# A change to a kernel

A Trainium2 kernel in Tile. Each change is traced through the code before it is run; then its result is given, and at the end why.

## The inputs

From the reference program:

~~~python
D_MODEL = 1024
BATCH = 1
SEQ = 256
DEPTH = 1
POOL_WINDOWS = (2, 4, 8, 16)
POOL_GROUPS = 4
POOL_GC = 64
POOL_W = POOL_GROUPS * POOL_GC
M_HEADS = 4
M_DH = 64
M_W = M_HEADS * M_DH
M_CONV = 4
M_CHUNK = 128
A_HEADS = 8
A_DH = 64
A_W = A_HEADS * A_DH
MOBA_BLOCK = 256
MOBA_TOPK = 3
Q_BLOCK = 128
MIX_W = POOL_W + M_W + A_W
OFF_MQK = POOL_W
OFF_MV = OFF_MQK + 2 * M_W
OFF_MO = OFF_MV + M_W
OFF_MI = OFF_MO + M_W
OFF_MF = OFF_MI + M_HEADS
OFF_A = OFF_MF + M_HEADS
IN_W = OFF_A + 3 * A_W
D_FF = 2816
FFN_CONV = 3
EPS = 1e-6
kernel_name = 'hybrid_pool_mlstm_moba_convffn'
_drawn_inputs = setup_inputs
def setup_inputs(seed: int = 0) -> dict:
    key = jax.random.key(seed)
    ks = jax.random.split(key, 18)
    nrm = jax.random.normal
    f32 = jnp.float32
    return {
        'x': nrm(ks[0], (BATCH, SEQ, D_MODEL), f32),
        'ln1_g': 1.0 + 0.02 * nrm(ks[1], (DEPTH, D_MODEL), f32),
        'w_in': nrm(ks[2], (DEPTH, D_MODEL, IN_W), f32) * D_MODEL ** -0.5,
        'pool_w': nrm(ks[3], (DEPTH, POOL_GROUPS, POOL_GC, POOL_GC), f32) * POOL_GC ** -0.5,
        'pool_scale': 1.0 + 0.1 * nrm(ks[4], (DEPTH, POOL_W), f32),
        'm_conv': nrm(ks[5], (DEPTH, M_CONV, 2 * M_W), f32) * M_CONV ** -0.5,
        'm_b_i': 0.1 * nrm(ks[6], (DEPTH, M_HEADS), f32),
        'm_b_f': jnp.linspace(3.0, 6.0, M_HEADS, dtype=f32)[None, :] + 0.01 * nrm(ks[7], (DEPTH, M_HEADS), f32),
        'm_norm_g': 1.0 + 0.02 * nrm(ks[8], (DEPTH, M_W), f32),
        'a_q_g': 1.0 + 0.02 * nrm(ks[9], (DEPTH, A_DH), f32),
        'a_k_g': 1.0 + 0.02 * nrm(ks[10], (DEPTH, A_DH), f32),
        'w_out': nrm(ks[11], (DEPTH, MIX_W, D_MODEL), f32) * MIX_W ** -0.5,
        'ln2_g': 1.0 + 0.02 * nrm(ks[12], (DEPTH, D_MODEL), f32),
        'w_up': nrm(ks[13], (DEPTH, D_MODEL, 2 * D_FF), f32) * D_MODEL ** -0.5,
        'ffn_conv': nrm(ks[14], (DEPTH, FFN_CONV, 2 * D_FF), f32) * FFN_CONV ** -0.5,
        'w_down': nrm(ks[15], (DEPTH, D_FF, D_MODEL), f32) * D_FF ** -0.5,
    }
def setup_inputs(seed=0):
    import zlib
    import numpy as np
    out = dict(_drawn_inputs(seed))
    spreads = {}
    factors = {'ln1_g': 3.854,
     'm_b_i': 195.212,
     'm_norm_g': 29.081,
     'a_q_g': 8.0,
     'a_k_g': 8.0,
     'ln2_g': 4.284}
    for name, (base, spread) in spreads.items():
        noise = np.random.default_rng([zlib.crc32(name.encode()), seed]).standard_normal(out[name].shape)
        drawn = base * np.exp(spread * noise) if base else spread * noise
        out[name] = __import__('jax').numpy.asarray(drawn.astype(out[name].dtype))
    for name, factor in factors.items():
        out[name] = (out[name] * factor).astype(out[name].dtype)
    return out
~~~

## The kernel

This version passes the check below. Parts that the changes do not touch are left out, as marked.

~~~python
from contextlib import ExitStack
import numpy as np
import concourse.bass as bass
import concourse.tile as tile
from concourse import mybir
from concourse._compat import with_exitstack
F32 = mybir.dt.float32
F32R = mybir.dt.float32r
BF16 = mybir.dt.bfloat16
AF = mybir.ActivationFunctionType
ALU = mybir.AluOpType
AX = mybir.AxisListType
P = 128
S = 256
D = 1024
KT = D // P
NT = S // P
# ... lines 18 to 21 left out
WIN = (2, 4, 8, 16)
# ... lines 23 to 35 left out
PLACE = {
# ... lines 37 to 41 left out
    7): 3.064854, ("sa", 1): 3.1, ("of", 0, 5): 3.25, ("of", 1, 5): 3.3, ("hi", 1, 0): 3.4, ("of", 0, 6): 3.45,
    ("lo", 1, 0): 3.5, ("hi", 1, 1): 3.55, ("lo", 1, 1): 3.6, ("of", 1, 6): 3.65, ("of", 0, 7): 3.7, ("of", 1,
    7): 3.75, ("sa", 2): 3.8, ("sa", 3): 3.85, ("hi", 1, 2): 3.9, ("lo", 1, 2): 3.92, ("h", 3): 3.934091, ("l",
    3): 3.95, ("hi", 1, 3): 4.667, "n1s": 5.06357, "sum": 5.16357, "setup": 5.29657, ("hi", 2, 0): 5.465431,
    "ld": 5.510634, ("lo", 1, 3): 5.56357, "n1g": 6.375886, "n1n": 6.376586, ("lo", 2, 0): 6.442435, ("hi", 2,
    1): 6.443135, ("of", 1): 6.502359, ("vi", 0): 6.667, ("lo", 2, 1): 6.702359, ("hi", 3, 0): 7.751561, ("vi",
    1): 7.8, ("lo", 3, 0): 9.2, ("of", 0): 9.4, "pg": 9.6, "ga": 9.8, "gain": 10.2, "gm": 10.4, "rbt":
    10.465689, "rb": 10.466389, "gs": 10.6, "bm": 10.8, ("hi", 3, 1): 11.2, ("lo", 3, 1): 11.4, ("hi", 4, 0):
    12.6, "br": 12.641628, ("hi", 5, 0): 12.657334, "gc": 12.8, ("hi", 4, 1): 12.891099, ("hi", 5, 1):
    12.891799, ("cz", "mq", 0): 13.25, ("lo", 4, 0): 13.5, ("cz", "mq", 1): 13.667496, "gco": 13.75, ("lo", 5,
    0): 14.5, ("cy", "mq", 0): 16.22563, ("hi", 6, 1): 16.431567, ("cy", "mq", 1): 16.681567, ("hi", 6, 0):
    16.900324, "gce": 17.336131, ("lo", 4, 1): 17.536131, ("ct", "mq", 0): 18.923608, ("lo", 6, 1): 19.123608,
    ("ct", "mq", 1): 19.333, ("lo", 5, 1): 19.356876, ("hi", 7, 0): 19.573608, ("cz", "mk", 0): 19.756439,
    ("hi", 7, 1): 19.974283, ("lo", 6, 0): 20.129047, ("cz", "mk", 1): 20.129747, ("cy", "mk", 0): 20.210096,
    ("cy", "mk", 1): 20.553096, ("ct", "mk", 0): 21.286, ("ct", "mk", 1): 21.429, "sig": 21.571, ("hi", 8, 0):
    21.695816, ("lo", 7, 0): 21.696516, ("si", ("mk", 0)): 21.76009, ("si", ("mq", 0)): 21.857, ("hq", "akA",
    0): 22.557677, ("si", ("mk", 1)): 22.558377, ("si", ("mq", 1)): 22.649106, ("lo", 7, 1): 22.667, ("gg", 1):
    23.363106, "bs": 23.429, ("wt", 3): 23.571, ("wt", 2): 23.714, ("gg", 0): 24.714, ("hq", "aqA", 1):
    24.820418, ("hq", "akA", 1): 24.857, ("plz", 0): 25.071, ("mS", 0): 25.143, ("wt", 0): 25.280511, ("hq",
    "aqA", 0): 25.281211, ("hs", "akA", 0): 25.319364, ("qe", "aqA", 0): 25.338098, ("mS", 1): 25.357, ("hs",
    "akA", 1): 25.429, ("hm", "akA"): 25.5, ("hg", "akA"): 25.571, ("qe", "aqA", 1): 25.740981, ("me", 2):
    25.786, ("me", 0): 25.801288, ("kn", "A"): 25.857, ("ke", "A", 0): 25.929, ("ke", "A", 1): 26.2, ("wt", 1):
    26.4, ("me", 3): 26.539857, ("me", 1): 26.6, ("hi", 10, 0): 26.8, ("plz", 1): 27.671124, ("kT", "A"):
    28.077, ("hi", 8, 1): 28.231, ("ko", "A", 0): 28.308, ("hs", "aqA", 0): 28.385, ("qT", "A"): 28.462, ("hs",
    "aqA", 1): 28.538, ("mN", 0): 28.615, ("qo", "A", 1): 28.692, ("hm", "aqA"): 28.769, ("ko", "A", 1): 28.846,
    ("md", 0): 28.923, ("hg", "aqA"): 29.1, ("lo", 8, 0): 29.2, ("qo", "A", 0): 29.3, ("S", "A", 0): 29.430955,
# ... lines 68 to 101 stand in the diff
PAIRS = {"A": ("akA", "aqA"), "B": ("akB", "aqB"), "V": ("avA", "avB")}
OUT_K = [0, 2, 4, 6]
N_IN = len(IN_UNITS)
N_OUT = len(OUT_K)
N_DOWN = D_FF // 256
U_OUT = N_IN
U_UP = U_OUT + N_OUT
# ... lines 109 to 115 stand in the diff
Q_MC = Q_G2 + KT
Q_PS = Q_MC + 16
Q_GQ = Q_PS + 2
Q_GK = Q_GQ + 1
Q_BI = Q_GK + 1
Q_BF = Q_BI + 1
Q_FC = Q_BF + 1
Q_END = Q_FC + 3 * 2 * NPAIR
@with_exitstack
def kernel_body(
    ctx: ExitStack,
    tc: tile.TileContext,
    x: bass.AP,
    w: bass.AP,
    wg: bass.AP,
    xt: bass.AP,
    params: bass.AP,
    consts: bass.AP,
    out: bass.AP,
):
    nc = tc.nc
    cpool = ctx.enter_context(tc.tile_pool(name="cpool", bufs=1))
    wpool = ctx.enter_context(tc.tile_pool(name="wpool", bufs=3))
    first_half = ExitStack()
    tpool = first_half.enter_context(tc.tile_pool(name="tpool", bufs=2))
# ... lines 141 to 144 left out
    mpool = first_half.enter_context(tc.tile_pool(name="mpool", bufs=1))
    ctx.enter_context(tc.manual_schedule())
    def big(name):
        return tpool.tile([P, D], F32, tag="big", name=name, bufs=3)
    def mid(name, n=S):
        return tpool.tile([P, 384], F32, tag="mid", name=name, bufs=7)[:, :n]
# ... lines 151 to 160 left out
    def load(u, at=None):
# ... lines 162 to 167 left out
        raw = at
        if at is None:
            raw = wpool.tile([P, UMAX], F32, tag="raw", name=f"{('raw', 'sum')[x]}{u}", bufs=RAW_BUFS)
        home[u, x] = at
# ... lines 172 to 180 left out
    def split_hi(u, part, parts):
        if u not in hi_t:
            hi_t[u] = wpool.tile([P, SLOT], F32R, tag="hi", name=f"hi{u}", bufs=HL_BUFS)
        n = unit_cols(u)
        s = slice(part * n // parts, (part + 1) * n // parts)
        nc.scalar.activation(hi_t[u][:, s], raw_t[u][:, s], AF.Copy)
    def split_lo(u, part, parts):
        if u not in lo_t:
            lo_t[u] = wpool.tile([P, SLOT], F32R, tag="lo", name=f"lo{u}", bufs=HL_BUFS)
        n = unit_cols(u)
        s = slice(part * n // parts, (part + 1) * n // parts)
# ... lines 192 to 200 left out
    ones = mpool.tile([P, P], F32, name="ones")
    par = cpool.tile([P, Q_END], F32, name="par")
    con = mpool.tile([P, C_END], F32, name="con")
    nc.gpsimd.memset(ones, 1.0)
    nc.gpsimd.affine_select(ident, ones, [[-1, P]], ALU.is_equal, 0.0, base=0, channel_multiplier=1)
    head = [wpool.tile([P, UMAX], F32, tag="raw", name=f"head{q}", bufs=RAW_BUFS) for q in range(2)]
    g1 = head[0][:, :KT]
    blocks = [head[q][:, KT * (q == 0):KT * (q == 0) + 4 * HB].rearrange("p (k c) -> p k c", c=HB) for q in range(2)]
    def xk(a, b):
        return blocks[a // 4][:, a % 4:a % 4 + b - a, :S]
    def wk(k):
        return blocks[k // 4][:, k % 4, S:]
    raw_t[1] = wpool.tile([P, UMAX], F32, tag="raw", name="raw1", bufs=RAW_BUFS)
    def first_load(p):
        a, b = PARTS[p]
        c = slice(KT * (a > 0) + HB * a, KT + HB * b)
        d = slice(KT * (0 < a < 4) + HB * (a % 4), KT * (a < 4) + HB * (a % 4 + b - a))
        nc.sync.dma_start(head[a // 4][:, d], xt[:, c])
    for p in range(len(PARTS)):
        first_load(p)
    for a in (0, 4):
        c = slice(a * UMAX // KT, (a + 4) * UMAX // KT)
        nc.sync.dma_start(raw_t[1][:, c], wg[:, c])
# ... lines 224 to 230 stand in the diff
    def table(name):
        nc.scalar.preload_act_table_set(name)
    def hi_lo(hi, lo, src):
        nc.scalar.activation(hi, src, AF.Copy)
        nc.vector.tensor_sub(lo, src, hi.bitcast(F32))
    def rsqrt(v, shape, tag):
        r = tpool.tile(shape, F32, tag=f"{tag}r0", name=f"{tag}r0")
        t = tpool.tile(shape, F32, tag=f"{tag}nt", name=f"{tag}nt")
        nc.scalar.activation(t, v, AF.Ln)
        nc.scalar.activation(r, t, AF.Exp, scale=-0.5)
        nc.vector.scalar_tensor_tensor(t, r, -0.5, r, op0=ALU.mult, op1=ALU.mult)
        nc.vector.tensor_mul(t, t, v)
        nc.vector.scalar_tensor_tensor(r, t, 1.5, r, op0=ALU.add, op1=ALU.mult)
        return r
    h_2 = cpool.tile([P, KT, 2, S], F32R, name="h_2")
    h_hi, h_lo = h_2[:, :, 0, :], h_2[:, :, 1, :]
    xn_t, sst = {}, {}
    def norm_square(t, c, parts, tag):
        if c == 0:
            sst[t] = tpool.tile([P, parts], F32, tag=f"ss{parts}", name=f"{tag}ss{t}")
        n = D // parts
        sq = big(f"{tag}sq{t}{c}")
# ... lines 253 to 260 left out
    def norm_apply(t, tag):
        r = rsqrt(sst[t], [P, 1], "row")
        xn = big(f"{tag}xn{t}")
        for c in range(2):
            s = slice(c * 512, c * 512 + 512)
# ... lines 266 to 272 left out
    def norm_transpose(t, tag):
        if t:
            up_t["r", t] = aux([P, 512], f"upr{t}")
        pts = [aux([P, 3, P], f"{tag}pt{t}_{b}") for b in range(3)]
# ... lines 277 to 279 left out
    def norm_evict(t, pts, g, ks=range(KT)):
        for k in [NORM_ORDER[i] for i in ks]:
            dh = h_hi[:, k, t * P:(t + 1) * P]
            dl = h_lo[:, k, t * P:(t + 1) * P]
            pt = pts[k // 3][:, k % 3, :]
            nc.scalar.activation(dh, pt, AF.Copy, scale=g[:, k:k + 1])
            nc.vector.scalar_tensor_tensor(dl, pt, g[:, k:k + 1], dh.bitcast(F32), op0=ALU.mult, op1=ALU.subtract)
# ... lines 287 to 296 left out
    def product_rows(u, dst, t, ks=range(KT)):
        hw, lw = operand(hi_t, u), operand(lo_t, u)
        ts_ = slice(t * P, (t + 1) * P)
        for two in zip(ks[::2], ks[1::2]):
            for k in two:
                nc.tensor.matmul(dst, h_hi[:, k, ts_], hw[:, k, :], start=k == 0, stop=False)
                nc.tensor.matmul(dst, h_lo[:, k, ts_], hw[:, k, :], start=False, stop=False)
            for k in two:
# ... lines 305 to 313 left out
    h_fb = wpool.tile([P, SLOT], F32, tag="hi", name="h_f", bufs=HL_BUFS)
    h_f = h_fb[:, :KT * S].rearrange("p (k c) -> p k c", c=S)
    sq1 = wpool.tile([P, SLOT], F32, tag="lo", name="sq1", bufs=HL_BUFS)[:, :KT * S]
    sqk = sq1.rearrange("p (k c) -> p k c", c=S)
    rb = mpool.tile([P, S], F32, name="rb")
# ... lines 319 to 321 left out
    def first_hi(q):
        ks = slice(*QUARTERS[q])
        nc.scalar.activation(h_hi[:, ks, :], h_f[:, ks, :], AF.Copy)
    def first_lo(q):
        ks = slice(*QUARTERS[q])
# ... lines 327 to 333 left out
    def first_square(q):
        ks = slice(*QUARTERS[q])
# ... lines 336 to 346 left out
    def first_factors():
        r = newton("n1")
        for t in range(NT):
            r_t[t] = r[:, t:t + 1]
            diag = mid(f"diag{t}", P)
# ... lines 352 to 358 left out
    def factors():
        nc.scalar.activation(rb, r_t["b"], AF.Copy)
    pieces = {}
    def put(key, f, *after, at=None):
        place = PLACE.get(key, at)
        if place is None:
            place = max(pieces[a][0] for a in after) + STEP
        for a in after:
            assert pieces[a][0] < place, (key, a)
        pieces[key] = (place, f, after)
    mix_hi = mpool.tile([P, KT, S], F32R, name="mix_hi")
    mix_lo = mpool.tile([P, KT, S], F32R, name="mix_lo")
    mask = mpool.tile([P, S], F32, name="mask")
    mb = mpool.tile([P, 3, 4, P], F32, name="mb")
    gg = mpool.tile([P, 1], F32, name="gg")
    v_aug = mpool.tile([P, NT, 4, 65], F32, name="v_aug")
    gates = mpool.tile([P, NT, 8], F32, name="gates")
    gm = mpool.tile([P, NT, 256], F32, name="gm")
    rows = mpool.tile([4, 2, S], F32, name="rows")
    cols = mpool.tile([P, NT, 8], F32, name="cols")
    av = mpool.tile([P, NT, 512], F32, name="av")
    ps_t, sb = {}, {}
# ... lines 381 to 392 left out
    def bulk_pair(name, t, half):
# ... lines 394 to 399 left out
        dst, ts_ = ps_t[name[0], t], slice(t * P, (t + 1) * P)
# ... lines 401 to 415 left out
            nc.tensor.matmul(ps_t["of", t], h_f[:, k, t * P:(t + 1) * P], wk(k), start=k == 0, stop=k == KT - 1)
    def evict_of(t):
        ps = ps_t["of", t]
        nc.scalar.activation(gates[:, t, 4:8], ps[:, 256:260], AF.Copy, scale=r_t[t])
        nc.scalar.activation(gm[:, t, :], ps[:, :256], AF.Copy, scale=r_t[t])
    def evict_vi(t):
        ps = ps_t["vi", t]
        nc.scalar.activation(gates[:, t, 0:4], ps[:, 256:260], AF.Copy, scale=r_t[t])
        nc.scalar.activation(v_aug[:, t, :, :64], ps[:, :256].rearrange("p (h e) -> p h e", e=64), AF.Copy,
                             scale=r_t[t])
# ... lines 426 to 429 left out
    def conv_y(name, j):
        y = mpool.tile([P, S], F32, name=f"{name}T{j}")
        nc.scalar.activation(y, sb["z", name, j], AF.Copy, scale=pcol(Q_MC + (0 if name == "mq" else 2) + j + 12))
        sb[name, j] = y
# ... lines 434 to 441 left out
    def sigmoids():
# ... lines 443 to 445 left out
        for key in QK:
            sb["sg", key] = mid("sg")
# ... lines 448 to 451 left out
    def gate_gain(t):
        nc.vector.tensor_mul(gm[:, t, :], gm[:, t, :], con[:, C_MN:C_MN + 256])
    def guess(key, v, shape, tag):
# ... lines 455 to 457 left out
        nc.scalar.activation(r, t, AF.Exp, scale=-0.5)
# ... lines 459 to 465 left out
    def head_squares(name, t):
        sq = mid(f"{name}sq{t}")
        nc.scalar.activation(sq, ps_t[name, t], AF.Square, scale=r_t[t])
# ... lines 469 to 479 left out
    def evict_q(name, t):
        q = mid(f"{name}{t}")
        nc.scalar.activation(q, ps_t[name, t], AF.Copy, scale=r_t[t])
# ... lines 483 to 490 left out
    def evict_k(g, t):
        k = mid(f"kn{g}{t}")
# ... lines 493 to 496 left out
    def qk_t(name):
        pt = aux([P, 2, S], f"{name}T")
        for j in range(2):
            for t in range(NT):
                nc.tensor.transpose(pt[:, j, t * P:(t + 1) * P], sb["row", name, t][:, j * P:(j + 1) * P], ident)
        ps_t["T", name] = pt
    def qk_out(name, j):
        y = mpool.tile([P, S], F32, name=f"{name}T{j}")
        nc.scalar.activation(y, ps_t["T", name][:, j, :], AF.Copy, scale=gg if name[1] == "k" else 1.0)
        sb[name, j] = y
    def evict_av(name, t):
        c = 256 * (name == "avB")
        nc.scalar.activation(av[:, t, c:c + 256], ps_t[name, t], AF.Copy, scale=r_t[t])
# ... lines 510 to 517 left out
    def gate_logs():
        fa = mid("fa")[:4, :]
        nc.scalar.activation(fa, ps_t["pg"][:, 1, :], AF.Abs, bias=b_f)
        nc.scalar.activation(fa, fa, AF.Exp, scale=-1.0)
        nc.scalar.activation(fa, fa, AF.Ln, bias=1.0)
        sb["fa"] = fa
    def gate_min():
        sb["mn"] = mid("mn")[:4, :]
        nc.vector.tensor_scalar(sb["mn"], ps_t["pg"][:, 1, :], b_f, 0.0, op0=ALU.add, op1=ALU.min)
    def gate_scans():
        mr = mid("mr", 384)[:4, :]
        nc.vector.tensor_tensor_scan(gc, sb["mn"], sb["fa"], 0.0, op0=ALU.add, op1=ALU.subtract)
        nc.vector.scalar_tensor_tensor(ar, ps_t["pg"][:, 0, :], b_i, gc, op0=ALU.add, op1=ALU.subtract)
        nc.vector.tensor_tensor_scan(mr[:, P:], ar, ar, 0.0, op0=ALU.max, op1=ALU.max)
        nc.vector.tensor_copy(mr[:, :P], mr[:, S:])
        nc.vector.tensor_add(gc, gc, mr[:, P:])
        sb["mr"] = mr
    def spread_max():
        sb["far"] = dpool.tile([3, 4, P], F32, name="far")
        nc.sync.dma_start(sb["far"].rearrange("b h c -> h b c"), sb["mr"].rearrange("h (b c) -> h b c", c=P))
# ... lines 538 to 550 left out
    def gate_cols_exp():
        nc.scalar.activation(cols[:, :, 4:8], ps_t["mcols"][:, :, 4:8], AF.Exp, scale=-1.0)
    def decay(h):
        e = mb[:, :, h, :]
        nc.scalar.activation(e[:, 1:], e[:, 1:], AF.Exp, bias=cols[:, 0, h:h + 1], scale=-1.0)
        nc.scalar.activation(e[:, 0], e[:, 0], AF.Exp, bias=cols[:, 1, h:h + 1], scale=-1.0)
        sb["wt", h] = e
    def mscore_t(j):
# ... lines 559 to 561 left out
        for s, o in ((0, slice(1, 3)), (1, 0)):
            for half in range(2):
                hs = slice(64 * half, 64 * half + 64)
                nc.tensor.matmul(ps_t["mS", 2 * j + half][:, o], k[hs, s * P:(s + 1) * P], q[hs, s * P:],
# ... lines 566 to 579 left out
    def mnum(t):
# ... lines 581 to 586 left out
        hm = mid(f"hm{t}").rearrange("p (h e) -> p h e", e=64)
        nc.vector.tensor_tensor(hm, num, rho.unsqueeze(2).to_broadcast([P, 4, 64]), op=ALU.mult)
        sb["hm", t] = hm
    def mnum_squares(t):
        sq = mid(f"hsq{t}").rearrange("p (h e) -> p h e", e=64)
        nc.scalar.activation(sq, sb["hm", t], AF.Square)
# ... lines 593 to 598 left out
    def mnum_guess(t):
        guess(("hm", t), sb["hv", t], [P, 4], "hm")
    def mnorm(t):
        hm, r = sb["hm", t], newton(("hm", t))
        nc.vector.tensor_tensor(hm, hm, r.unsqueeze(2).to_broadcast([P, 4, 64]), op=ALU.mult)
        hf = hm.rearrange("p h e -> p (h e)")
        nc.vector.tensor_mul(hf, hf, gm[:, t, :])
        sb["hf", t] = hf
    def mout_t(t):
        pt = aux([P, 2, P], f"hmT{t}")
        for j in range(2):
            nc.tensor.transpose(pt[:, j, :], sb["hf", t][:, j * P:(j + 1) * P], ident)
        ps_t["hmT", t] = pt
    def out_hi(dst, key):
        nc.scalar.activation(mix_hi[dst], ps_t[key], AF.Copy)
    def out_lo(dst, key):
        nc.vector.tensor_sub(mix_lo[dst], ps_t[key], mix_hi[dst].bitcast(F32))
    spans = ((0, slice(0, P)), (1, slice(P, 384)))
    def score_t(g, j):
        q, k = sb["aq" + g, j], sb["ak" + g, j]
        pss = [aux([P, 384], f"S{g}{j}{half}") for half in range(2)]
        for o, t in ((slice(0, P), slice(0, P)), (slice(P, 384), slice(P, S))):
            for half in range(2):
                hs = slice(64 * half, 64 * half + 64)
                nc.tensor.matmul(pss[half][:, o], q[hs, t], k[hs, :t.stop], start=True, stop=True)
        ps_t["S", g, j] = pss
    def prob_max(g, j):
        pss, rq = ps_t["S", g, j], sb["rq", g]
        mx = tpool.tile([P, 2, NT], F32, tag="mx", name=f"mx{g}{j}")
        pr = big(f"pr{g}{j}")[:, :768].rearrange("p (h c) -> p h c", c=384)
        sb["pr", g, j] = pr
        for half in range(2):
            for t, s in spans:
                nc.vector.tensor_tensor_reduce(pr[:, half, s], pss[half][:, s], mask[:, P - P * t:], 1.0, 3 * NEG,
                                               op0=ALU.add, op1=ALU.max, accum_out=mx[:, half, t:t + 1])
        for half in range(2):
            nc.vector.scalar_tensor_tensor(mx[:, half, :], mx[:, half, :], -1.0, rq[:, :, 2 * j + half],
                                           op0=ALU.mult, op1=ALU.mult)
        sb["mx", g, j] = mx
    def prob_exp(g, j):
        pr, rq, mx = sb["pr", g, j], sb["rq", g], sb["mx", g, j]
        sm = tpool.tile([P, 2, NT], F32, tag="sm", name=f"sm{g}{j}")
        for half in range(2):
            for t, s in spans:
                nc.scalar.activation(pr[:, half, s], pr[:, half, s], AF.Exp, bias=mx[:, half, t:t + 1],
                                     scale=rq[:, t, 2 * j + half:2 * j + half + 1],
# ... lines 645 to 651 left out
    def prob_div_act(g, j):
        pr, sm = sb["pr", g, j]
        for t, s in spans:
            nc.scalar.activation(pr[:, 0, s], pr[:, 0, s], AF.Copy, scale=sm[:, 0, t:t + 1])
    def probs_t(g, j, half):
        pr = sb["pr", g, j][0]
        pt = aux([P, 384], f"PT{g}{j}{half}")
        for c in range(0, 384, P):
            nc.tensor.transpose(pt[:, c:c + P], pr[:, half, c:c + P], ident)
        ps_t["PT", g, j, half] = pt
    def probs_sb(g, j, half):
        p = mid(f"pts{g}{j}{half}", 384)
        if half:
            nc.vector.tensor_copy(p, ps_t["PT", g, j, half])
        else:
            nc.scalar.activation(p, ps_t["PT", g, j, half], AF.Copy)
        sb["PT", g, j, half] = p
    def attn_t(g, j):
        tix = 2 * (g == "B") + j
        po = aux([P, S], f"O{g}{j}")
        for s in range(2):
            for half in range(2):
                hd = slice((2 * tix + half) * 64, (2 * tix + half) * 64 + 64)
                o, pts = po[64 * half:64 * half + 64, :], sb["PT", g, j, half]
                if s == 0:
                    nc.tensor.matmul(o, av[:, 0, hd], pts[:, :S], start=True, stop=False)
                else:
                    nc.tensor.matmul(o[:, P:], av[:, 1, hd], pts[:, S:], start=False, stop=True)
        ps_t["O", g, j] = po
    def pool_z(j):
        z = mid(f"plz{j}", 16 + S)
        nc.gpsimd.memset(z[:, :16], 0.0)
        nc.vector.tensor_mul(z[:, 16:], ps_t["pool", j], rb)
        low, high = WIN[2 * j], WIN[2 * j + 1]
        cur, width = z, 1
        while width < high:
            nxt = mid(f"plz{j}{width}", 16 + S)
# ... lines 689 to 700 stand in the diff
        nc.tensor.matmul(py, con[:, C_PW + j * P:C_PW + (j + 1) * P], sb["pld", j], start=True, stop=True)
        ps_t["ply", j] = py
    def pool_hi(j):
        nc.scalar.activation(mix_hi[:, j, :], ps_t["ply", j], AF.Copy, scale=pcol(Q_PS + j))
    def pool_lo(j):
        nc.vector.scalar_tensor_tensor(mix_lo[:, j, :], ps_t["ply", j], pcol(Q_PS + j),
                                       mix_hi[:, j, :].bitcast(F32), op0=ALU.mult, op1=ALU.subtract)
    acc = {}
    def rows_product(u, lhs, kk, first, last, t, cs=(0, 1), ks=(0, 1), sub=(0, 512)):
        hw = hi_t[u][:, :2048].rearrange("p (k c) -> p k c", c=D)
        lw = lo_t[u][:, :2048].rearrange("p (k c) -> p k c", c=D)
        tok = slice(t * P, (t + 1) * P)
        for k in ks:
            st, sp = first and k == 0, last and k == 1
            lh, ll = lhs[0][:, kk + k, tok], lhs[1][:, kk + k, tok]
            for i, (a, b) in enumerate(((lh, hw), (lh, lw), (ll, hw))):
                for c in cs:
                    o, n = 512 * c + sub[0], sub[1] - sub[0]
                    nc.tensor.matmul(acc[t, c][:, :n], a, b[:, k, o:o + n], start=st and i == 0, stop=sp and i == 2)
    def w_out(i, t, k, cs=(0, 1)):
        if i == 0 and k == 0:
            for c in range(2):
                acc[t, c] = mm([P, 512], f"wo{t}{c}")
        rows_product(U_OUT + i, (mix_hi, mix_lo), OUT_K[i], i == 0, i == 3, t, cs, (k,))
    def residual(t, c):
        s = slice(c * 512, c * 512 + 512)
        nc.vector.tensor_add(xs[:, t, s], acc[t, c], xs[:, t, s])
    def do(f, *a):
        return lambda: f(*a)
    NP = len(PARTS)
    for p in range(NP):
        put(("f", p), do(first_full, p), at=2 * p - 11)
        for t in range(NT):
            put(("of", t, p), do(of_rows, t, p), ("f", p), *([("of", t, p - 1)] if p else []),
                *([("of", 0, p)] if t else [("of", 1, p - 1)] if p else []), at=2 * p - 9.5 + 0.2 * t)
    for q in range(4):
        f = [("f", p) for p in range(*QUARTERS[q])]
        put(("h", q), do(first_hi, q), *f, at=2 * q - 8.5)
        put(("l", q), do(first_lo, q), ("h", q), at=2 * q - 8)
    for q in range(4):
        put(("hi", 1, q), do(split_hi, 1, q, 4), at=(-0.5, 0, 4.4, 4.5)[q])
        put(("lo", 1, q), do(split_lo, 1, q, 4), ("hi", 1, q), at=(0.5, 1, 4.45, 4.55)[q])
    for q in range(4):
        put(("sq", q), do(first_square, q), at=2 * q - 8.45)
    put("ld", next_loads, ("of", 1, NP - 1), *((n, q) for n in ("h", "l", "sq") for q in range(4)), at=0.5)
    for n in range(4):
        put(("sa", n), do(first_add, n),
            *((("sq", 2 * n), ("sq", 2 * n + 1)) if n < 2 else (("sa", 0), ("sa", 1)) if n == 2 else (("sa", 2),)),
            at=(-5.5, -1.2, -1, 3.94)[n])
    put("n1s", first_sums_t, ("sa", 3), at=4.55)
    put("sum", first_mean, "n1s", at=4.65)
    n = 4
    done, part = {}, {}
    for name in IN_UNITS[1:]:
        two = name[0] in PAIRS
        f = bulk_pair if two else bulk_rows if name == "vi" else bulk_cols
        order = [(0, 0), (0, 1), (1, 0), (1, 1)]
        for j, half in sorted(order, key=lambda o: o[::-1]) if two or name == "vi" else order:
            put(("b", n), do(f, name, j, half), at=n)
            for m in PAIRS[name[0]] if two else (name,):
# ... lines 761 to 764 left out
    for i, t in OUT_ORDER:
        for k in range(2):
            put(("b", n), do(w_out, i, t, k), at=n)
            done["wo", i, t] = ("b", n)
            n += 1
    for c in range(2):
        for i in (2, 3):
            for k in range(2):
                put(("b", n), do(w_out, i, 1, k, (c,)), at=n)
# ... lines 774 to 776 left out
    for u in range(2, U_UP + 2):
        for q in range(2):
            at = SPLITS[h] if h < len(SPLITS) else SPLITS[-1] + 2 * (h - len(SPLITS) + 1)
            put(("hi", u, q), do(split_hi, u, q, 2), at=at)
            put(("lo", u, q), do(split_lo, u, q, 2), ("hi", u, q), at=at + 1)
            h += 1
    put("n1g", lambda: guess("n1", n1v, [P, NT], "n1"), "sum", at=4.7)
    put("n1n", do(first_factors), "n1g", at=4.8)
    put("rbt", factors_t, "n1n")
    put("rb", factors, "rbt")
    for t in range(NT):
        put(("of", t), do(evict_of, t), "n1n", ("of", t, NP - 1))
        put(("vi", t), do(evict_vi, t), "n1n", done["vi", t])
    put("setup", setup, at=8.2)
    put("gain", setup_gain, at=8.2)
    put("pg", gates_t, ("of", 0), ("of", 1), ("vi", 0), ("vi", 1))
    put("ga", gate_logs, "pg")
    put("gm", gate_min, "pg")
    put("gs", gate_scans, "ga", "gm")
    put("bm", spread_max, "gs")
    put("br", spread_back, "bm")
    put("bs", mask_max, "br")
    put("gc", gate_cols_t, "gs")
    put("gco", gate_cols, "gc")
# ... lines 801 to 807 stand in the diff
        for j in range(2):
            put(("cz", name, j), do(conv_z, name, j), "rb", done[name, j])
            put(("cy", name, j), do(conv_y, name, j), ("cz", name, j))
            put(("ct", name, j), do(conv_taps, name, j), ("cy", name, j))
    put("sig", sigmoids, ("of", 0), ("of", 1), *(("ct", *k) for k in QK))
    for k in QK:
        put(("si", k), do(silu, k), "sig")
    for t in range(NT):
        put(("gg", t), do(gate_gain, t), "sig")
    for h in range(4):
        put(("wt", h), do(decay, h), "bs", "gco")
    for j in range(2):
        put(("mS", j), do(mscore_t, j), ("si", ("mq", j)), ("si", ("mk", j)))
        for h in (2 * j, 2 * j + 1):
            put(("me", h), do(mscore, h), ("mS", j), ("wt", h))
    for t in range(NT):
        put(("mN", t), do(mnum_t, t), *(("me", h) for h in range(4)), ("vi", 0), ("vi", 1), "setup")
        put(("md", t), do(mnum, t), ("mN", t), "gce")
        put(("mq2", t), do(mnum_squares, t), ("md", t))
        put(("mr", t), do(mnum_sums, t), ("mq2", t))
        put(("ml", t), do(mnum_guess, t), ("mr", t))
        put(("mn", t), do(mnorm, t), ("ml", t), ("gg", t))
        put(("mT", t), do(mout_t, t), ("mn", t))
        dst = (slice(None), slice(2, 4), slice(t * P, (t + 1) * P))
        put(("mh", t), do(out_hi, dst, ("hmT", t)), ("mT", t))
        put(("mlo", t), do(out_lo, dst, ("hmT", t)), ("mh", t))
    for g in "AB":
        for name in ("ak" + g, "aq" + g):
            for t in range(NT):
                put(("hq", name, t), do(head_squares, name, t), "n1n", done[name, t])
                put(("hs", name, t), do(head_sums, name, t), ("hq", name, t))
                if name[1] == "q":
                    put(("qe", name, t), do(evict_q, name, t), "n1n", done[name, t])
            put(("hm", name), do(head_mean, name), ("hs", name, 0), ("hs", name, 1))
            put(("hg", name), do(head_guess, name), ("hm", name))
        put(("kn", g), do(k_norm, g), ("hg", "ak" + g))
        for t in range(NT):
            put(("ke", g, t), do(evict_k, g, t), ("kn", g))
        put(("qn", g), do(q_norm, g), ("hg", "aq" + g))
        put(("kT", g), do(qk_t, "ak" + g), ("ke", g, 0), ("ke", g, 1))
        put(("qT", g), do(qk_t, "aq" + g), ("qe", "aq" + g, 0), ("qe", "aq" + g, 1))
        for j in range(2):
            put(("ko", g, j), do(qk_out, "ak" + g, j), ("kT", g), "gain")
            put(("qo", g, j), do(qk_out, "aq" + g, j), ("qT", g))
        for j in range(2):
            put(("S", g, j), do(score_t, g, j), ("ko", g, j), ("qo", g, j), "setup")
            put(("mx", g, j), do(prob_max, g, j), ("S", g, j), ("qn", g))
            put(("ex", g, j), do(prob_exp, g, j), ("mx", g, j))
            put(("dv", g, j), do(prob_div, g, j), ("ex", g, j))
            put(("da", g, j), do(prob_div_act, g, j), ("dv", g, j))
            for half in range(2):
                put(("PT", g, j, half), do(probs_t, g, j, half), ("dv", g, j) if half else ("da", g, j))
                put(("pt", g, j, half), do(probs_sb, g, j, half), ("PT", g, j, half))
    for t in range(NT):
        for g in "AB":
            put(("av", g, t), do(evict_av, "av" + g, t), "n1n", done["av" + g, t])
    for g in "AB":
        for j in range(2):
            tix = 2 * (g == "B") + j
            dst = (slice(None), 4 + tix, slice(None))
            put(("O", g, j), do(attn_t, g, j), ("pt", g, j, 0), ("pt", g, j, 1), ("av", g, 0), ("av", g, 1))
            put(("oh", g, j), do(out_hi, dst, ("O", g, j)), ("O", g, j))
            put(("ol", g, j), do(out_lo, dst, ("O", g, j)), ("oh", g, j))
# ... lines 871 to 878 left out
    made = ((("pll", 0), ("pll", 1)), (("mlo", 0), ("mlo", 1)), (("ol", "A", 0), ("ol", "A", 1)),
            (("ol", "B", 0), ("ol", "B", 1)))
    for n in range(4, n_end):
        if n < 8:
            half = part[n][1]
            need(("b", n), *(("lo", 1, q) for q in range(2 * half, 2 * half + 2)),
                 *(("l", q) for q in range(2 * half + 2)))
        elif n < 44:
            need(("b", n), ("lo", *part[n]))
        elif n < 56:
            i, t = OUT_ORDER[(n - 44) // 2]
            need(("b", n), ("lo", U_OUT + i, n % 2), *(made[i][t:t + 1] if i == 1 else made[i]))
# ... lines 891 to 896 left out
    put("n2a", lambda: [norm2_add(0, 0), norm2_add(0, 1), norm_scale(0, "n2")], done["wo", 3, 0],
        at=n_end - 4 + 0.5)
    put("n2t", do(norm2_transpose, 0), "n2a", at=n_end - 2 + 0.3)
    put("n2e", lambda: norm_evict(0, n2[0], g2), "n2t", at=n_end - 2 + 0.5)
    put("n2r", do(residual, 1, 0), ("b", n_end - 5), "n2a", at=n_end - 2 + 0.4)
    put("n2f", do(split_hi, U_UP + 2, 0, 4), ("hi", U_UP + 1, 1), at=n_end - 1 + 0.4)
    put("n2b", do(norm_square, 1, 0, 2, "n2"), "n2r", "n2e", at=n_end - 1 + 0.5)
# ... lines 904 to 906 left out
    def up_rows(t, ks):
        if t == 0 and ks[0] == 0:
            up_t["r", t] = mm([P, 512], f"upr{t}")
        ts_ = slice(t * P, (t + 1) * P)
# ... lines 911 to 917 left out
    def up_rows_out(t):
        up_r[t] = a_sv[:, 2 * t:2 * t + 2, :].rearrange("p j t -> p (j t)")
        nc.scalar.activation(up_r[t], up_t["r", t], AF.Copy)
# ... lines 921 to 944 left out
    slot = {2 * i + k: 2 * n + k for n, i in enumerate(SEVEN) for k in range(2)}
    upool = ctx.enter_context(tc.tile_pool(name="upool", bufs=1))
# ... lines 947 to 950 left out
    for n in range(MORE_RAW):
        more_raw.append(upool.tile([P, 2048], F32, name=f"more_raw{n}"))
# ... lines 953 to 977 left out
    def up_sum(i):
        ps = up_t[i]
        zl = pair(f"zl{i}").rearrange("p (j t) -> p j t", t=S)
        nc.scalar.activation(zl, ps[:, :, S:], AF.Copy)
# ... lines 982 to 984 left out
    def up_last(i):
        for j in range(2):
            n = 10 + 2 * i + j
            y_t[i, j] = one(f"fy{i}{j}") if i > 1 else a_sv[:, n, :]
            nc.scalar.activation(y_t[i, j], up_t[i][j], AF.Copy, scale=pcol(Q_FC + i + NPAIR * j + 4 * NPAIR))
# ... lines 990 to 1002 left out
    def up_out_hi(i):
        n = P if i in slot and i % 2 == 0 else S
        nc.scalar.activation(a_hi[:, i, :n], y_t[i, 1][:, :n], AF.Copy)
# ... lines 1006 to 1010 left out
    def far_step(i, n):
        b = w[U_DOWN + i].rearrange("p (b c) -> p b c", c=512)
        at, src, block = ((slice(0, 1), b, 0), (slice(1, 3), b, 2), (slice(3, 4), b, 1), (slice(0, 2), b, 3),
                          (slice(2, 3), s_far[i], 0), (slice(3, 4), s_far[i], 2))[n]
        nc.gpsimd.dma_start(s_far[i][:, at, :], src[:, block:block + 1, :].to_broadcast([P, at.stop - at.start, 512]),
# ... lines 1016 to 1108 left out
    def half_hl(h, l, src, s):
        nc.scalar.activation(h[:, s], src, AF.Copy)
        nc.vector.tensor_sub(l[:, s], src, h[:, s].bitcast(F32))
    def sums(i):
        u = U_DOWN + i
        raw, s = raw_t[u], s_raw[i]
        hi_t[u], p_hi[i] = (wpool.tile([P, SLOT], F32R, tag="hi", name=f"{n}{u}", bufs=HL_BUFS) for n in ("hi", "ph"))
        lo_t[u], p_lo[i] = (wpool.tile([P, SLOT], F32R, tag="lo", name=f"{n}{u}", bufs=HL_BUFS) for n in ("lo", "pl"))
# ... lines 1117 to 1119 left out
        halves = slice(0, 768), slice(768, 1536)
        if d:
            d[0]()
        nc.scalar.activation(hi_t[u][:, halves[0]], raw[:, halves[0]], AF.Copy)
        nc.vector.tensor_sub(lo_t[u][:, halves[0]], raw[:, halves[0]], hi_t[u][:, halves[0]].bitcast(F32))
        yield
        nc.scalar.activation(hi_t[u][:, halves[1]], raw[:, halves[1]], AF.Copy)
# ... lines 1127 to 1134 left out
        half_hl(p_hi[i], p_lo[i], s[:, :D], slice(0, D))
        hi_lo(*s_hl[i], a_sv[:, 2 * n:2 * n + 2, :].rearrange("p k t -> p (k t)"))
        half_hl(p_hi[i], p_lo[i], s[:, D:2048], slice(D, 2 * D))
        load_next(u, 1)
        yield
    def prepare(i):
        if i in SEVEN:
            for _ in sums(i):
# ... lines 1143 to 1146 left out
    def combine():
        x = [[xs[:, t, c * 512:c * 512 + 512] for c in range(2)] for t in range(NT)]
        m1, v = pair("m1"), pair("mv")
        nc.scalar.activation(m1, m_t[1], AF.Copy)
# ... lines 1151 to 1158 left out
    def finish(t, c, sub=(0, 512), queue=nc.sync):
        s = slice(c * 512 + sub[0], c * 512 + sub[1])
# ... lines 1161 to 1165 left out
    first = sums(SEVEN[0])
# ... lines 1167 to 1177 left out
    for i in range(N_DOWN):
        pairs.append(pairs[-1] + 1 + (i in SEVEN))
    ready = 3
    for i in range(LAST[0]):
        while ready < N_DOWN and pairs[ready + 1] - HL_BUFS <= pairs[i]:
# ... lines 1183 to 1205 left out
def _units(w_in, w_out, w_up, w_down):
    off = {"mq": 256, "mk": 512, "aqA": 1288, "aqB": 1544, "akA": 1800, "akB": 2056, "avA": 2312, "avB": 2568,
# ... lines 1208 to 1214 left out
    w = np.zeros((N_UNITS, P, 2048), np.float32)
    for u, n in enumerate(IN_UNITS):
        if n in off:
            w[u] = cols(w_in[:, off[n]:off[n] + 256])
        elif n[0] in PAIRS:
            r = slice(512 * int(n[1]), 512 * int(n[1]) + 512)
            w[u] = quad(np.concatenate([w_in[r, off[m]:off[m] + 256] for m in PAIRS[n[0]]], 1))
    wf = np.concatenate([w_in[:, 1024:1280], w_in[:, 1284:1288]], 1)
    wg = cols(np.concatenate([w_in[:, 768:1024], w_in[:, 1280:1284]], 1))
    for i, kk in enumerate(OUT_K):
        w[U_OUT + i] = rows(w_out[kk * P:(kk + 2) * P])
    up = [np.concatenate([w_up[:, i * P:(i + 1) * P], w_up[:, D_FF + i * P:D_FF + (i + 1) * P]], 1)
          for i in range(NPAIR)]
    for i in range(2):
        w[U_UP + i] = quad(np.concatenate(up[:2], 1)[512 * i:512 * i + 512])
    for i in range(2, NPAIR):
        w[U_UP + i] = cols(up[i])
    for i in range(N_DOWN):
        w[U_DOWN + i] = rows(w_down[2 * i * P:(2 * i + 2) * P])
        if i in SEVEN:
            w[U_DOWN + i] = w[U_DOWN + i].reshape(P, 4, 512)[:, (0, 2, 3, 1)].reshape(P, 2048)
    return w, wf, wg
def _params(v):
    p = np.zeros((P, Q_END), np.float32)
    p[:, Q_G2:Q_G2 + KT] = v["ln2_g"][0].reshape(KT, P).T
    p[:, Q_MC:Q_MC + 16] = v["m_conv"][0].reshape(16, P).T
    p[:, Q_PS:Q_PS + 2] = v["pool_scale"][0].reshape(2, P).T
    p[:64, Q_GQ] = p[64:, Q_GQ] = v["a_q_g"][0]
    p[:64, Q_GK] = p[64:, Q_GK] = v["a_k_g"][0]
    p[:4, Q_BI] = v["m_b_i"][0]
    p[:4, Q_BF] = v["m_b_f"][0]
    p[:, Q_FC:Q_FC + 6 * NPAIR] = v["ffn_conv"][0].reshape(6 * NPAIR, P).T
    return p
def _xt(v, wf):
    b = np.concatenate([v["x"][0].T.reshape(KT, P, S), wf.reshape(KT, P, HB - S)], 2)
    return np.ascontiguousarray(np.concatenate([v["ln1_g"][0].reshape(KT, P).T,
# ... lines 1251 to 1261 stand in the diff
    return c
def kernel(**inputs):
    import concourse.bacc as _bacc
    import concourse.tile as _tile
    from concourse.bass_utils import run_bass_kernel_spmd as _run
    v = {k: np.asarray(a) for k, a in inputs.items()}
    w, wf, wg = _units(v["w_in"][0], v["w_out"][0], v["w_up"][0], v["w_down"][0])
    arrays = {
        "in_x": v["x"][0], "in_w": w, "in_wg": wg, "in_xt": _xt(v, wf), "in_params": _params(v),
        "in_consts": _consts(v),
    }
    nc = _bacc.Bacc("TRN2", target_bir_lowering=False, num_devices=1)
    args = [nc.dram_tensor(n, a.shape, F32, kind="ExternalInput").ap() for n, a in arrays.items()]
    args.append(nc.dram_tensor("out_y", (S, D), F32, kind="ExternalOutput").ap())
    with _tile.TileContext(nc) as tc:
        kernel_body(tc, *args)
    r = _run(nc, [arrays], core_ids=[0])
    return r.results[0]["out_y"].reshape(1, S, D)
~~~

## The check

Each version is built for the chip and then run in the instruction-level simulator with its race detector on. The run must end, and the outputs must be finite and agree with the reference within bounds. A version can fail by a data race, a semaphore race, a deadlock, NaN or inf, wrong values, a read of memory that it has not written, or a refusal by the build. The simulator fills memory that was never written with NaN and refuses most reads of bytes that still belong to an earlier tile. Tile gives a tile its slot at its first write; tiles of one tag take their slots in the order in which the code first writes them, while other ready work may be reordered; a deadlock over slots is found when the kernel is built. The race detector takes semaphore waits and drains, with what follows from them, as order. Queue order serves between TensorE's matmuls and transposes, except in the row-tile case below; on another engine it does not order a compute instruction's write after an earlier compute instruction's read, whatever the distance. It also counts as data races, when nothing orders them, two engines on one PSUM bank and 32-partition quadrant, reads included; two matmuls from different row tiles of one tiling mode into one bank and quadrant; and two Pool instructions in which different Q7 cores both read or both write the same 16 partitions, the cores being counted from each operand's start partition. A wait on an engine's compute instruction covers its earlier compute instructions. Most reads of SBUF or PSUM bytes last written under another tensor's name are refused, padding included.

## Change 1, to the kernel above

~~~diff
--- before.py
+++ after.py
@@ -68,34 +68,34 @@
     ("qn", "A"): 29.7, ("mx", "A", 0): 29.8, ("hi", 9, 0): 29.819585, ("hi", 9, 1): 29.837926, ("S", "A", 1):
     29.850134, ("mx", "A", 1): 29.9, ("lo", 8, 1): 30.125, ("lo", 9, 0): 30.25, ("mN", 1): 30.375, ("ex", "A",
     0): 30.625, ("md", 1): 30.875, ("ex", "A", 1): 31.5, ("dv", "A", 1): 32.2, ("mq2", 1): 32.4, ("lo", 9, 1):
-    32.877487, ("mq2", 0): 33.333, ("mr", 1): 33.733215, ("mr", 0): 33.975695, ("ml", 1): 34.286, ("hi", 11, 0):
-    34.344179, ("dv", "A", 0): 34.344879, ("lo", 10, 0): 34.429, ("hq", "akB", 0): 34.451695, ("qe", "aqB", 0):
-    34.571, ("hs", "akB", 0): 34.613683, ("mn", 1): 34.714, ("qe", "aqB", 1): 35.222, ("da", "A", 0): 35.333,
-    ("hq", "akB", 1): 35.556, ("hs", "akB", 1): 35.667, ("ml", 0): 35.750007, ("hm", "akB"): 35.778, ("hq",
-    "aqB", 1): 35.889, ("lo", 11, 0): 36.083, ("hq", "aqB", 0): 36.167, ("PT", "A", 0, 1): 36.25, ("qT", "B"):
-    36.333, ("pt", "A", 0, 1): 36.483143, ("ply", 1): 36.5, ("hg", "akB"): 36.542704, ("kn", "B"): 36.543404,
-    ("hs", "aqB", 0): 36.833, ("ke", "B", 0): 36.917, ("hi", 11, 1): 37.167, ("ke", "B", 1): 37.5, ("qo", "B",
-    0): 37.567146, ("hi", 10, 1): 37.567846, ("plh", 1): 37.667, ("pll", 1): 37.833, ("hs", "aqB", 1): 38.333,
-    ("PT", "A", 0, 0): 38.5, ("mT", 1): 38.667, ("mn", 0): 38.785611, ("kT", "B"): 39.111, ("qo", "B", 1):
-    39.222, ("mh", 1): 39.405301, ("hi", 12, 1): 39.464752, ("ko", "B", 0): 39.499666, ("mlo", 1): 39.556,
-    ("lo", 10, 1): 39.667, ("hi", 13, 1): 39.778, ("pt", "A", 0, 0): 40.129899, ("hi", 13, 0): 40.667, ("ply",
-    0): 41.01191, ("hm", "aqB"): 41.167, ("lo", 11, 1): 41.5, ("hg", "aqB"): 41.640284, ("S", "B", 0):
-    41.676097, ("ko", "B", 1): 41.842097, ("qn", "B"): 42.080097, ("hi", 12, 0): 42.152097, ("av", "A", 0):
-    42.214, ("mx", "B", 0): 42.286, ("PT", "A", 1, 1): 42.357, ("da", "A", 1): 42.399139, ("lo", 13, 0): 42.429,
-    ("mT", 0): 42.571, ("mh", 0): 42.643, ("mlo", 0): 42.714, ("plh", 0): 42.786, ("pll", 0): 42.857, ("av",
-    "B", 0): 42.929, ("ex", "B", 0): 43.2, ("pt", "A", 1, 1): 43.4, ("PT", "A", 1, 0): 43.6, ("av", "B", 1):
-    44.066788, ("S", "B", 1): 44.121934, ("lo", 12, 0): 44.333, ("mx", "B", 1): 44.667, ("pt", "A", 1, 0): 45.5,
-    ("av", "A", 1): 45.947298, ("O", "A", 0): 46.25, ("O", "A", 1): 46.375, ("hi", 14, 1): 46.625, ("lo", 14,
-    1): 46.829552, ("lo", 12, 1): 46.875, ("ex", "B", 1): 48.333, ("dv", "B", 1): 48.667, ("oh", "A", 1):
-    49.333, ("dv", "B", 0): 49.867136, ("ol", "A", 1): 50.077, ("da", "B", 1): 50.154, ("PT", "B", 1, 0):
-    50.231, ("hi", 14, 0): 50.308, ("lo", 13, 1): 50.385, ("da", "B", 0): 50.462, ("PT", "B", 0, 0): 50.538,
-    ("oh", "A", 0): 50.846, ("PT", "B", 0, 1): 50.905698, ("ol", "A", 0): 50.923, ("PT", "B", 1, 1): 50.982698,
-    ("pt", "B", 0, 0): 51.1, ("lo", 14, 0): 51.169245, ("pt", "B", 1, 1): 51.2, ("pt", "B", 0, 1): 51.242237,
-    ("pt", "B", 1, 0): 51.3, ("hi", 16, 0): 51.4, ("O", "B", 0): 51.6, ("lo", 16, 0): 51.7, ("hi", 15, 0):
-    51.868274, ("O", "B", 1): 51.9, ("lo", 15, 0): 52.333, ("oh", "B", 0): 52.667, ("oh", "B", 1): 53.25, ("ol",
-    "B", 1): 53.5, ("ol", "B", 0): 53.75, ("hi", 16, 1): 57.06196, ("hi", 15, 1): 58.81196, ("lo", 16, 1):
-    59.06196, ("lo", 15, 1): 59.31196, "n2a": 61.227888, "n2t": 61.561888, "n2r": 62.144888, "n2f": 62.5, "n2e":
-    62.75, "n2b": 63.05,
+    32.877487, ("pla", 0): 33., ("mq2", 0): 33.333, ("mr", 1): 33.733215, ("mr", 0): 33.975695, ("pla", 1): 34.,
+    ("ml", 1): 34.286, ("hi", 11, 0): 34.344179, ("dv", "A", 0): 34.344879, ("lo", 10, 0): 34.429, ("hq", "akB",
+    0): 34.451695, ("qe", "aqB", 0): 34.571, ("hs", "akB", 0): 34.613683, ("mn", 1): 34.714, ("qe", "aqB", 1):
+    35.222, ("da", "A", 0): 35.333, ("hq", "akB", 1): 35.556, ("hs", "akB", 1): 35.667, ("ml", 0): 35.750007,
+    ("hm", "akB"): 35.778, ("hq", "aqB", 1): 35.889, ("lo", 11, 0): 36.083, ("hq", "aqB", 0): 36.167, ("PT",
+    "A", 0, 1): 36.25, ("qT", "B"): 36.333, ("pt", "A", 0, 1): 36.483143, ("ply", 1): 36.5, ("hg", "akB"):
+    36.542704, ("kn", "B"): 36.543404, ("hs", "aqB", 0): 36.833, ("ke", "B", 0): 36.917, ("hi", 11, 1): 37.167,
+    ("ke", "B", 1): 37.5, ("qo", "B", 0): 37.567146, ("hi", 10, 1): 37.567846, ("plh", 1): 37.667, ("pll", 1):
+    37.833, ("hs", "aqB", 1): 38.333, ("PT", "A", 0, 0): 38.5, ("mT", 1): 38.667, ("mn", 0): 38.785611, ("kT",
+    "B"): 39.111, ("qo", "B", 1): 39.222, ("mh", 1): 39.405301, ("hi", 12, 1): 39.464752, ("ko", "B", 0):
+    39.499666, ("mlo", 1): 39.556, ("lo", 10, 1): 39.667, ("hi", 13, 1): 39.778, ("pt", "A", 0, 0): 40.129899,
+    ("hi", 13, 0): 40.667, ("ply", 0): 41.01191, ("hm", "aqB"): 41.167, ("lo", 11, 1): 41.5, ("hg", "aqB"):
+    41.640284, ("S", "B", 0): 41.676097, ("ko", "B", 1): 41.842097, ("qn", "B"): 42.080097, ("hi", 12, 0):
+    42.152097, ("av", "A", 0): 42.214, ("mx", "B", 0): 42.286, ("PT", "A", 1, 1): 42.357, ("da", "A", 1):
+    42.399139, ("lo", 13, 0): 42.429, ("mT", 0): 42.571, ("mh", 0): 42.643, ("mlo", 0): 42.714, ("plh", 0):
+    42.786, ("pll", 0): 42.857, ("av", "B", 0): 42.929, ("ex", "B", 0): 43.2, ("pt", "A", 1, 1): 43.4, ("PT",
+    "A", 1, 0): 43.6, ("av", "B", 1): 44.066788, ("S", "B", 1): 44.121934, ("lo", 12, 0): 44.333, ("mx", "B",
+    1): 44.667, ("pt", "A", 1, 0): 45.5, ("av", "A", 1): 45.947298, ("O", "A", 0): 46.25, ("O", "A", 1): 46.375,
+    ("hi", 14, 1): 46.625, ("lo", 14, 1): 46.829552, ("lo", 12, 1): 46.875, ("ex", "B", 1): 48.333, ("dv", "B",
+    1): 48.667, ("oh", "A", 1): 49.333, ("dv", "B", 0): 49.867136, ("ol", "A", 1): 50.077, ("da", "B", 1):
+    50.154, ("PT", "B", 1, 0): 50.231, ("hi", 14, 0): 50.308, ("lo", 13, 1): 50.385, ("da", "B", 0): 50.462,
+    ("PT", "B", 0, 0): 50.538, ("oh", "A", 0): 50.846, ("PT", "B", 0, 1): 50.905698, ("ol", "A", 0): 50.923,
+    ("PT", "B", 1, 1): 50.982698, ("pt", "B", 0, 0): 51.1, ("lo", 14, 0): 51.169245, ("pt", "B", 1, 1): 51.2,
+    ("pt", "B", 0, 1): 51.242237, ("pt", "B", 1, 0): 51.3, ("hi", 16, 0): 51.4, ("O", "B", 0): 51.6, ("lo", 16,
+    0): 51.7, ("hi", 15, 0): 51.868274, ("O", "B", 1): 51.9, ("lo", 15, 0): 52.333, ("oh", "B", 0): 52.667,
+    ("oh", "B", 1): 53.25, ("ol", "B", 1): 53.5, ("ol", "B", 0): 53.75, ("hi", 16, 1): 57.06196, ("hi", 15, 1):
+    58.81196, ("lo", 16, 1): 59.06196, ("lo", 15, 1): 59.31196, "n2a": 61.227888, "n2t": 61.561888, "n2r":
+    62.144888, "n2f": 62.5, "n2e": 62.75, "n2b": 63.05,
 }
 SPLITS = (4.6, 5.6, 7.6, 9.6, 10.6, 11.6, 12.6, 13.6, 14.6, 16.6)
 IN_UNITS = ["of", "vi", "mq", "mk", "A0", "A1", "pool", "B0", "B1", "V0", "V1"]
@@ -109,7 +109,8 @@
 U_DOWN = U_UP + NPAIR
 N_UNITS = U_DOWN + N_DOWN
 C_RCNT = 0
-C_MN = C_RCNT + 2 * S
+C_INV = C_RCNT + 2 * 16
+C_MN = C_INV + 2
 C_PW = C_MN + 256
 C_END = C_PW + 2 * P
 Q_G2 = 0
@@ -224,7 +225,6 @@
     load(2)
     nc.sync.dma_start(par, params)
     nc.sync.dma_start(con, consts)
-    rcnt = con[:, :C_MN].rearrange("p (j c) -> p j c", c=S)
     g2 = par[:, Q_G2:Q_G2 + KT]
     def pcol(c):
         return par[:, c:c + 1]
@@ -689,12 +689,20 @@
             nc.gpsimd.memset(nxt[:, :16], 0.0)
             r = slice(0, P) if 2 * width <= low else slice(64, P)
             nc.gpsimd.tensor_add(nxt[r, 16:], cur[r, 16:], cur[r, 16 - width:16 + S - width])
-            if 2 * width > low:
-                nc.gpsimd.tensor_copy(nxt[:64, 16:], cur[:64, 16:])
             cur, width = nxt, 2 * width
+            if width == low:
+                sb["pls", j, 0] = cur
+        sb["plz", j], sb["pls", j, 1] = z, cur
+        for h in range(2):
+            r = slice(64 * h, 64 * h + 64)
+            few = sb["pls", j, h][r, 16:32]
+            nc.gpsimd.tensor_mul(few, few, con[r, C_RCNT + 16 * j:C_RCNT + 16 * j + 16])
+    def pool_mean(j):
         d = mid(f"pld{j}")
-        nc.gpsimd.tensor_mul(d, cur[:, 16:], rcnt[:, j, :])
-        nc.gpsimd.tensor_sub(d, d, z[:, 16:])
+        for h in range(2):
+            r = slice(64 * h, 64 * h + 64)
+            nc.scalar.activation(d[r, :], sb["pls", j, h][r, 16:], AF.Copy, scale=con[r, C_INV + j:C_INV + j + 1])
+        nc.gpsimd.tensor_sub(d, d, sb["plz", j][:, 16:])
         sb["pld", j] = d
     def pool_t(j):
         py = aux([P, S], f"ply{j}")
@@ -801,7 +809,8 @@
     put("gce", gate_cols_exp, "gc")
     for j in range(2):
         put(("plz", j), do(pool_z, j), "rb", "setup", done["pool", j])
-        put(("ply", j), do(pool_t, j), ("plz", j), at=(27.9, 23.9)[j])
+        put(("pla", j), do(pool_mean, j), ("plz", j))
+        put(("ply", j), do(pool_t, j), ("pla", j), at=(27.9, 23.9)[j])
         put(("plh", j), do(pool_hi, j), ("ply", j))
         put(("pll", j), do(pool_lo, j), ("plh", j))
     for name in ("mq", "mk"):
@@ -1251,11 +1260,12 @@
                                                 b.transpose(1, 0, 2).reshape(P, KT * HB)], 1))
 def _consts(v):
     c = np.zeros((P, C_END), np.float32)
-    t = np.arange(S) + 1.0
+    t = np.arange(16) + 1.0
     for g in range(4):
-        b = C_RCNT + S * (g // 2)
+        b = C_RCNT + 16 * (g // 2)
         r = slice(64 * (g % 2), 64 * (g % 2) + 64)
-        c[r, b:b + S] = 1.0 / np.minimum(t, WIN[g])
+        c[r, b:b + 16] = WIN[g] / np.minimum(t, WIN[g])
+        c[r, C_INV + g // 2] = 1.0 / WIN[g]
         b = C_PW + P * (g // 2) + 64 * (g % 2)
         c[r, b:b + 64] = v["pool_w"][0, g]
     c[:, C_MN:C_MN + 256] = v["m_norm_g"][0][None]
~~~

### Trace

1. The hunks, in order.
 - `PLACE` gains `("pla", 0): 33.` and `("pla", 1): 34.`; the entries after them are the same values re-wrapped.
 - `C_MN` moves from 512 to 34: `C_RCNT` shrinks to 2*16 columns and `C_INV` takes two.
 - The `rcnt` view is dropped.
 - `pool_z` loses its `tensor_copy` and its tail. It keeps `z` and two sums in `sb` and scales 16 columns in place on Pool.
 - The new `pool_mean` allocates `d` (tag "mid"), runs two ACT copies and one Pool subtract.
 - `put` gains "pla" between "plz" and "ply".
 - `_consts` fills the two new fields.

2. Constants. For g = 0..3, `b = C_RCNT + 16 * (g // 2)` gives 0, 0, 16, 16, with rows 0-63 or 64-127. `C_INV + g // 2` is column 32 or 33 and C_MN = 34. The kernel reads `C_RCNT + 16 * j` over 16 columns and `C_INV + j`, so the indices agree. The maths also agrees: sum * (W / min(t, W)) * (1 / W) is sum / min(t, W) for t up to 16, and for t > 16 every W ≤ 16 leaves the plain 1/W. The only visible use of the old view was the removed multiply.

3. The window loop, j = 0 (low 2, high 4). Width 1: 2 <= 2, so all rows are added; width becomes 2 and `sb["pls", 0, 0]` is that tile. Width 2: 4 > 2, so only rows 64-127 are added, width 4, and `sb["pls", 0, 1]` is that tile. For j = 1 (8, 16), widths 1, 2 and 4 add all rows; the tile reached at width 8 is `pls[1, 0]`, and the width-8 pass adds rows 64-127 into `pls[1, 1]`. Are rows 0-63 of the last tile, unwritten now that the copy is gone, ever read? `few` and the activation take `pls[j, 1]` with r = 64..127 and `pls[j, 0]` with r = 0..63. The unwritten part is never touched.

4. Does the in-place multiply spoil the second window? It touches rows 0-63 of `pls[j, 0]` after the loop, while the last add reads rows 64-127 of that tile. The rows are disjoint, so the values hold.

5. Operands of the new instructions. Pool `tensor_mul` has both inputs and its output in SBUF, with starts at 0 or 64 alike. The ACT copy takes `scale=con[r, ...]`, a [64, 1] operand on the same rows as its input; the ScalarE page of the Trainium skill allows a per-partition scale. `d` is written on both halves before the subtract reads it. Nothing here is illegal.

6. Placement assertions. `put` demands a later place: plz 25.071 and 27.671124, then pla 33 and 34, then ply 41.01191 and 36.5. All hold, so the build gets as far as the slots.

7. Slots of "mid": `bufs=7`. What does each `pool_z` hold when it ends? Before, only `d` lived on from `pool_z`, up to `ply`. Now `z`, `pls[j, 0]` and `pls[j, 1]` live until `pool_mean`, which reads all three. For j = 0 the loop makes exactly those three tiles. For j = 1 it makes five: z and four sums, of which the width-1 and width-2 results are released once the next add has read them. So each j pins three slots, and both together pin six from "plz" 1 (27.67) to "pla" 0 (33).

8. Which tiles of the tag are first written after "plz" 1 and before "pla" 0? By the printed places:
 - ("md", 0) 28.923: `hm = mid(f"hm{t}")`, hm0.
 - ("md", 1) 30.875: hm1.
 - ("mq2", 1) 32.4: hsq1.
 - ("pla", 0) 33: `d = mid(f"pld{j}")`.
 - ("mq2", 0) 33.333: hsq0.

 Pinned before them: z0, two sums of j = 0, z1, two sums of j = 1. That is 6 of 7. hm0 takes the seventh and hm1 finds none.

9. Can a slot come free for hm1? There are two possible sources.
 - hm0: `mnorm` rewrites it in place, `sb["hf", t] = hf` is a view of it, and `mout_t` reads that at ("mT", 0) 42.571. Could that be pulled forward? "mn" 0 needs "ml" 0, then "mr" 0, then "mq2" 0, whose hsq0 is itself a "mid" tile first written after hm1, hsq1 and pld0. So hm0 cannot be released before hm1 has a slot.
 - The six pool tiles: their last readers are in `pool_mean`. For j = 0 the activations read `pls` and write `d`, and `tensor_sub(d, d, sb["plz", j][:, 16:])` reads z. `d` is a new "mid" tile ordered after hm1 and hsq1. No reader of the pinned tiles can run until pld0 has a slot, and pld0 must follow hm1 in the tag. For j = 1, pld1 comes later still.

 The circle is closed: hm1 waits for a pool tile's release, the release waits for `pool_mean`, and `pool_mean` waits for a slot behind hm1.

10. Would moving other ready work break it? First writes of one tag keep their order, and every instruction that could release one of the seven writes, or depends on, a later tile of that tag. No permutation of queues helps.

11. Could the trouble start even earlier? At 25.071, hq aqA 1 (24.82) and three pool tiles are live, then hq aqA 0 (25.28) and qe aqA 0 and 1 (25.338, 25.741). The akA squares go as "hs" 0 and 1 of akA run. That makes seven if the squares live until "hs" of aqA (28.385 and 28.538), and ke A 0 at 25.929 would then wait for one of them. The bodies of `head_sums` and `evict_k` are partly left out, so this earlier stall stays possible rather than shown. It only adds pressure; step 9 does not need it.

12. Was the old layout within seven at the same place? After "plz" 1 it pinned pld0 and pld1 only, and hm0, hm1, hsq1 and hsq0 bring that to six. So the change turns two pinned slots into six, and the count agrees with a passing predecessor.

13. Remaining places. `ply` depends on "pla" and reads `sb["pld", j]`, set there. `gate_gain` reads `con[:, C_MN:C_MN + 256]` through the constant, and `C_PW` moves with it. Nothing further appears.

14. Weighing. Arithmetic, shapes and bytes hold. The certain fault on every schedule is the slot cycle over "mid": six pool tiles plus hm0 fill seven slots, and hm1, hsq1 and pld0 stand in front of the only releases. Slot cycles are found when the kernel is built, so no race or value fault can be met first. The forecast is a deadlock.

Verdict before the run: it deadlocks (chance of passing: 4 in 100).

### Result

The version deadlocked.

~~~text
DeadlockException: Deadlock detected!
Tile raw12_773 (needed by I-774, InstDMACopy from kernel.py::179) is waiting for a slot of tag 'raw' of pool 'wpool' (bufs=4); all of that tag's slots are held by raw10_467, raw11_534, raw8_448, raw9_473.
Tile knA0_626 (needed by I-627, InstTensorTensor from kernel.py::493) is waiting for a slot of tag 'mid' of pool 'tpool' (bufs=7); all of that tag's slots are held by aqA0_603, aqA1_617, aqAsq0_599, aqAsq1_564, plz01_583, plz02_586, plz0_580.
If the tiles on a line above must be live at the same time, raise bufs= for their tag or give some of them another tag.
  line 1286, in kernel: with _tile.TileContext(nc) as tc:
~~~

## Trying a fix

Step 11 names this stall: on the 'mid' line, knA0 waits behind plz0, plz01, plz02, aqAsq0, aqAsq1, aqA0 and aqA1, seven of seven. The 'raw' line is likely its consequence. Placing each "pla" early releases the pool tiles; it also breaks the later cycle of steps 7 to 9.

~~~diff
--- before.py
+++ after.py
@@ -69,5 +69,5 @@
     29.850134, ("mx", "A", 1): 29.9, ("lo", 8, 1): 30.125, ("lo", 9, 0): 30.25, ("mN", 1): 30.375, ("ex", "A",
     0): 30.625, ("md", 1): 30.875, ("ex", "A", 1): 31.5, ("dv", "A", 1): 32.2, ("mq2", 1): 32.4, ("lo", 9, 1):
-    32.877487, ("pla", 0): 33., ("mq2", 0): 33.333, ("mr", 1): 33.733215, ("mr", 0): 33.975695, ("pla", 1): 34.,
+    32.877487, ("pla", 0): 25.1, ("mq2", 0): 33.333, ("mr", 1): 33.733215, ("mr", 0): 33.975695, ("pla", 1): 29.35,
     ("ml", 1): 34.286, ("hi", 11, 0): 34.344179, ("dv", "A", 0): 34.344879, ("lo", 10, 0): 34.429, ("hq", "akB",
     0): 34.451695, ("qe", "aqB", 0): 34.571, ("hs", "akB", 0): 34.613683, ("mn", 1): 34.714, ("qe", "aqB", 1):
~~~

At 25.1 at most akAsq0, akAsq1, aqAsq1, three pool tiles and pld0 are live: seven. Only pld0 then stays, as before the change. At 29.35 the count is pld0, three tiles of j = 1, hm0 and pld1: six, ahead of hm1. Both places come after the transposes or squares whose slots they need. Left-out readers, queue order on ScalarE and an access hazard hidden by the deadlock remain risks, but smaller ones. Chance of passing: 84 in 100.

The patched version passed the check.

The run confirms that the build finds its slots and the check passes; it was not run on a chip. It cures the fault for the check. It gives up part of the delay between the pool sums and the means. "Both places come after the transposes or squares whose slots they need" fails for 25.1, which needs none: its count reaches seven before the akA "hs" readers at 25.319. The two places were not tested apart.

## Why change 1 failed

The rules that decide: slots of one tag go in first-write order, `tc.manual_schedule()` makes each engine issue its instructions in the order written, and a deadlock over slots is found at the build. Before the change `d` was made inside `pool_z`, so of the pool tiles only pld0 outlived it. That one and the two squares and two q tiles made five of `bufs=7`, with room for both tiles of `evict_k`. With the change, z and both sums of j = 0 stay instead of pld0, which makes seven, and their readers in `pool_mean` are placed at 33, behind knA0. The squares and q tiles are read from 28.385 on, also placed after knA0 at 25.929. Under `tc.manual_schedule()` the transposes of ("qT", "A"), which read the q tiles, stay behind those of ("kT", "A"), which need both tiles of `evict_k`; for the squares the printed lines do not show the reader's engine, since the body of `head_sums` is left out, and the message shows that all seven were still held.

On a chip. The build stops while the instructions are being ordered, so no program exists and nothing reaches a chip.

The trace in hindsight. The forecast was right, by the right mechanism at the wrong place. Step 7 decided it: the pool tiles stay pinned until `pool_mean`. Step 14's "six pool tiles plus hm0 fill seven slots" is false as the fault met, since the build stops before "plz" 1 has its slots. The result settles step 11's doubt, which rested on left-out bodies; its "It only adds pressure" is false, for this was the first stop. Step 8 lists hsq0 (33.333) as written "before "pla" 0", which is at 33. Step 12 tested only the later place. The hm1 cycle of step 9 was never reached by itself; the patched version lacks it, because both "pla" places now stand before hm1 is first written.

To carry over. When a change delays the last reader of tiles in a shared tag, count that tag's live tiles at every first write from their creation onward, starting with the earliest, not only near the new reader.
